# A change to a kernel

A Trainium2 kernel in raw Bass. Each change is traced through the code before it is run; then its result is given, and at the end why.

## The inputs

From the reference program:

~~~python
D_MODEL = 1024
BATCH = 1
SEQ = 1024
DEPTH = 1
N_MEM = 256
HEAD_DIM = 64
N_DIL_HEADS = 8
N_FOX_HEADS = 8
DIL_WIDTH = N_DIL_HEADS * HEAD_DIM
FOX_WIDTH = N_FOX_HEADS * HEAD_DIM
MIX_WIDTH = DIL_WIDTH + FOX_WIDTH
IN_WIDTH = 3 * DIL_WIDTH + 3 * FOX_WIDTH + N_FOX_HEADS
DIL_CONFIGS = ((128, 1), (512, 4), (2048, 16))
BLOCK = 128
N_XATTN_HEADS = 4
XATTN_HEAD_DIM = D_MODEL // N_XATTN_HEADS
D_FF = 4 * D_MODEL
EPS = 1e-6
NEG = -1e30
kernel_name = "hybrid_dilated_fox_block"
_drawn_inputs = setup_inputs
def setup_inputs(seed: int = 0) -> dict:
    key = jax.random.key(seed)
    ks = jax.random.split(key, 16)
    f32 = jnp.float32
    def w(k, shape):
        return jax.random.normal(k, shape, f32) * shape[0] ** -0.5
    def gain(k):
        return 1.0 + 0.05 * jax.random.normal(k, (D_MODEL,), f32)
    return {
        "x": jax.random.normal(ks[0], (BATCH, SEQ, D_MODEL), f32),
        "mem": jax.random.normal(ks[1], (BATCH, N_MEM, D_MODEL), f32),
        "g_mix": gain(ks[2]),
        "w_in": w(ks[3], (D_MODEL, IN_WIDTH)),
        "b_forget": 0.1 * jax.random.normal(ks[4], (N_FOX_HEADS,), f32),
        "w_out": w(ks[5], (MIX_WIDTH, D_MODEL)),
        "g_xattn": gain(ks[6]),
        "g_mem": gain(ks[7]),
        "w_xq": w(ks[8], (D_MODEL, N_XATTN_HEADS * XATTN_HEAD_DIM)),
        "w_xk": w(ks[9], (D_MODEL, N_XATTN_HEADS * XATTN_HEAD_DIM)),
        "w_xv": w(ks[10], (D_MODEL, N_XATTN_HEADS * XATTN_HEAD_DIM)),
        "w_xo": w(ks[11], (N_XATTN_HEADS * XATTN_HEAD_DIM, D_MODEL)),
        "g_mlp": gain(ks[12]),
        "w_up": w(ks[13], (D_MODEL, D_FF)),
        "w_down": w(ks[14], (D_FF, D_MODEL)),
        "g_final": gain(ks[15]),
    }
def setup_inputs(seed=0):
    import zlib
    import numpy as np
    out = dict(_drawn_inputs(seed))
    spreads = {}
    factors = {'b_forget': 2.707, 'g_xattn': 8.0, 'g_mem': 7.854, 'g_mlp': 6.335}
    for name, (base, spread) in spreads.items():
        noise = np.random.default_rng([zlib.crc32(name.encode()), seed]).standard_normal(out[name].shape)
        drawn = base * np.exp(spread * noise) if base else spread * noise
        out[name] = __import__('jax').numpy.asarray(drawn.astype(out[name].dtype))
    for name, factor in factors.items():
        out[name] = (out[name] * factor).astype(out[name].dtype)
    return out
~~~

## The kernel

This version passes the check below. Parts that the changes do not touch are left out, as marked.

~~~python
import math
from contextlib import ExitStack
import numpy as np
import concourse.bass as bass
from concourse import mybir
P = 128
T = 1024
D = 1024
KT = D // P
TT = T // P
HALF = 512
N_MEM = 256
MT = N_MEM // P
HEAD = 64
PAIRS = 8
STEPS = 16
# ... lines 17 to 22 left out
GATE_COL = 6 * PAIRS // 2 * P
KB = 1024
V_, Q_, K_, GATE_ = range(4)
# ... lines 26 to 40 stand in the diff
    total = PRODUCTS * len(PAIR_TILES) if has_next else 0
    order = []
    done = early = 0
    complete = None
    for u in range(STEPS):
        if u + 1 < STEPS or has_next:
            order.append(("QK", u + 1))
# ... lines 48 to 79 stand in the diff
           ("T", 2), ("O", 0, 0), ("N", 4), ("S", 5),
           ("T", 3), ("O", 0, 1), ("N", 5), ("S", 6),
           ("T", 4), ("O", 1, 0), ("N", 6), ("S", 7),
# ... lines 83 to 92 stand in the diff
    ALU, ACT, AX = mybir.AluOpType, mybir.ActivationFunctionType, mybir.AxisListType
    x_t = x[0].rearrange("(t p) d -> t p d", p=P)
# ... lines 95 to 97 left out
        return w.rearrange("(k p) n -> p k n", p=P)
# ... lines 99 to 104 stand in the diff
    act_hi = at("act_hi", [P, KT, T], f32r, 0)
    act_lo = at("act_lo", [P, KT, T], f32r, 32)
# ... lines 107 to 113 stand in the diff
    rstd0 = at("rstd0", [P, 2], f32, 96.8125)
# ... lines 115 to 117 left out
    x_neg = at("x_neg", [P, 3, X_HEADS], f32, 97.0625)
# ... lines 119 to 125 stand in the diff
    raw = [at(f"raw{i}", [P, 1024], f32, 122 + 4 * i) for i in range(2)]
    sets = [[134 + 32 * a + 16 * h for h in range(2)] for a in range(2)]
    qhl = [[at(f"qhl{a}{h}", [P, T], f32r, sets[a][h]) for h in range(2)] for a in range(2)]
# ... lines 129 to 147 stand in the diff
    a_gain = at("a_gain", [P, D], f32, 174)
    c_hn = [at(f"c_hn{i}", [P, D], f32, 174 + 4 * i) for i in range(2)]
    c_gain = at("c_gain", [P, D], f32, 182)
# ... lines 151 to 167 left out
    with ExitStack() as ctx:
        def sem(name):
            return ctx.enter_context(nc.semaphore(name))
        psS = [ctx.enter_context(nc.psum_tensor(f"psS{i}", [P, 1024], f32)) for i in range(2)]
        psG = [ctx.enter_context(nc.psum_tensor(f"psG{i}", [P, HALF], f32)) for i in range(2)]
        psO = ctx.enter_context(nc.psum_tensor("psO", [P, 2, HALF], f32))
        psX = [psS[0][:], psS[1][:], psO[:].rearrange("p a n -> p (a n)")]
        consts_loaded = sem("consts_loaded")
        b_loaded = sem("b_loaded")
# ... lines 177 to 187 stand in the diff
        gate_lo_done = sem("gate_lo_done")
# ... lines 189 to 195 left out
        tile_done = sem("tile_done")
# ... lines 197 to 214 stand in the diff
        n_var = sem("n_var")
# ... lines 216 to 231 left out
        sq_out = sem("sq_out")
# ... lines 233 to 245 stand in the diff
        def pair_slot(par, chunk):
            return (3 * (1 - par) + chunk) % 2
        OUT_SLOTS = (3, 4, 5, 6, 0, 1, 2, 7)
# ... lines 249 to 256 stand in the diff
                i = (0, 0, 0, 0, 1, 0, 1, 0)[m]
# ... lines 258 to 260 left out
        C_OUT, C_XK, C_XV, C_XQ, C_XO, C_MLP = 0, 8, 16, 24, 32, 40
        G_OUT = B_TILES
# ... lines 263 to 265 left out
        G_PV = G_XQ + 2 * KT
# ... lines 267 to 279 stand in the diff
            return w[:, :, c:c + P]
        @block.sync
        def _(sp):
            def gain(i, dst, g):
                sp.dma_start(dst[:], g.rearrange("(a d) -> a d", a=1).to_broadcast([P, D])).then_inc(gain_loaded[i], 16)
            def raw_pair(p, j, col=None):
                src = w_in_k[:, :, bass.ds(col, P)] if col is not None else pair_cols(w_in_k, p, j)
                if not isinstance(p, int) or 3 * p + j:
                    sp.wait_ge(lo_done, p * 3 + j)
                    sp.sem_inc(raw_gate, 1)
                sp.dma_start(raw[0][:].rearrange("p (k n) -> p k n", n=P), src).then_inc(rawB, 16)
# ... lines 291 to 321 left out
            def pair_loads(it, p, par):
# ... lines 323 to 331 left out
                if not static:
                    raw_pair(p + 2, V_, v_col)
                    raw_pair(p + 2, Q_, ((p + 2) // 4) * 1024 + (p + 2) * P)
                    if par == 1:
                        sp.wait_ge(max_done, p * 16 + 16)
                        sp.dma_start(mask[:], masks_c[bass.ds(turn, 1), :, :].rearrange("o p n -> (o p) n")).then_inc(mask_loaded, 16)
# ... lines 338 to 343 left out
            def rows(r):
                return r[:].rearrange("p (k n) -> p k n", n=HALF)
            def cols(r):
# ... lines 347 to 369 stand in the diff
            out_block(7)
# ... lines 371 to 377 left out
            for m in range(8):
                raw_block(C_XO + m, m % 2, two_rows(w_xo_k, m // 4, m % 4), rows)
                if m == 5:
                    sp.wait_ge(tile_done, G_XO)
# ... lines 382 to 388 left out
            sp.wait_ge(tile_done, G_MLP + (GROUPS - 1) * MLP_TILES + 8)
            gain(4, f_gain, g_final)
            for t in range(TT):
                sp.wait_ge(n_hn, N_F + t + 1)
# ... lines 393 to 398 stand in the diff
                n = len(parts)
                for k, (sh, sl, mh, ml) in enumerate(parts):
                    nc.tensor.matmul(dst, sh, mh, start=(k == 0), stop=False)
                    nc.tensor.matmul(dst, sh, ml, start=False, stop=False)
                    mm = nc.tensor.matmul(dst, sl, mh, start=False, stop=(k == n - 1))
# ... lines 404 to 406 left out
            def proj(j, chunk, half, r0, r1, slots):
                for r in range(r0, r1):
                    k, part = divmod(r, 3)
# ... lines 410 to 413 left out
                    mm = nc.tensor.matmul(psG[j % 2][:], a, b, start=(r == 0), stop=(r == 23))
                    if r == 23:
                        mm.then_inc(tile_done, 1)
            def scores(par, h, qb, u):
                n = (qb + 1) * P
                rows_q = slice(qb * P, (qb + 1) * P)
                for c in range(0, n, HALF):
                    dst = psS[u % 2][:, c:min(n, c + HALF)]
# ... lines 422 to 441 left out
            for j, (chunk, half) in enumerate(FIRST_TILES):
# ... lines 443 to 450 left out
                if j >= 2:
                    pe.wait_ge(tile_out, j - 1)
# ... lines 453 to 459 left out
            pe.wait_ge(tile_out, PRO_TILES - 1)
            scores(0, 0, 0, 0)
            def out_product(t, r):
                k, part = divmod(r, 3)
# ... lines 464 to 476 stand in the diff
                    kind, u = ev[0], ev[1]
                    h, qb = STEP[u % STEPS]
                    if kind == "T":
                        pe.wait_ge(exp_done, p * 16 + (u + 1))
                        for b in range(qb + 1):
                            mm = nc.tensor.transpose(psS[u % 2][:, b * P:(b + 1) * P], S_of(u)[:, b * P:(b + 1) * P], ident[:])
# ... lines 483 to 518 stand in the diff
                        chunk, half = PAIR_TILES[j]
                        if r0 == 0:
                            pe.wait_ge(tile_out, body_tile(p, j - 2))
                            if half == 0:
                                pe.wait_ge(lo_done, p * 3 + (3 + chunk + 1))
# ... lines 524 to 537 stand in the diff
                    return 64 * ((p + 1) // 2 + 1)
                return (p + (2 + par)) * 32
            with pe.Fori(0, 3) as it:
# ... lines 541 to 544 left out
            def token_tile(psum, t, slots4):
                parts = []
                for k in range(KT):
                    i = slots4[k // 2]
                    cs = slice((k % 2) * HALF, (k % 2 + 1) * HALF)
                    tok = slice(t * P, (t + 1) * P)
                    parts.append((act_hi[:, k, tok], act_lo[:, k, tok], w_hi[i][:, cs], w_lo[i][:, cs]))
                return split_products(psum[:], parts)
            def residual_product(g0, block0, w_slots, n0, hn, halves, before):
                for half in halves:
                    for t in range(TT):
# ... lines 556 to 559 left out
                        pe.wait_ge(tile_out, g - 1)
# ... lines 561 to 583 stand in the diff
                if t == 1:
# ... lines 585 to 701 left out
        def _(act):
# ... lines 703 to 733 left out
            def qk_hi_out(j, chunk, half, a):
                tok = slice(half * HALF, (half + 1) * HALF)
                for h in range(2):
                    src = psG[j % 2][h * HEAD:(h + 1) * HEAD, :]
                    places = (qhl[a][h][0:HEAD, tok], qb_[a][h][0:HEAD, tok]) if chunk == Q_ else \
# ... lines 739 to 742 left out
            for j, (chunk, half) in enumerate(FIRST_TILES):
                if chunk in (Q_, K_) and j < PRO_TILES - 1:
                    act.wait_ge(tile_done, j + 1)
                    qk_hi_out(j, chunk, half, 0)
                if chunk == V_ and half == 1:
                    act.wait_ge(tile_out, 5)
# ... lines 749 to 751 left out
                    act.wait_ge(gate_act, 2)
# ... lines 753 to 763 stand in the diff
                    i, n = raw_of(m)
# ... lines 765 to 788 stand in the diff
                    elif kind == "tile" and PAIR_TILES[u][0] != V_ and u != LAST:
                        act.wait_ge(tile_done, body_tile(p, u))
                        qk_hi_out(u, *PAIR_TILES[u], 1 - par)
                    ahead = SPLIT_AT.get((kind, u))
                    if ahead and has_next and (splits or ahead < 3):
                        act.wait_ge(tile_done, body_tile(p, {1: -1, 2: 1, 3: 4}[ahead]))
                        split_hi(w_hi[pair_slot(par, ahead)][:], raw[0][:], hi_done, (rawB, p * 48 + 16 * (ahead + 2)))
            with act.Fori(0, 3) as it:
                for par in range(2):
# ... lines 798 to 806 stand in the diff
            sq(N_M + 1, m_in[:], (m_loaded[1], 16))
# ... lines 808 to 914 left out
        def _(dve):
            def lo_part(dst, src, hi, sem_):
                nc.vector.tensor_tensor(dst, src, hi.bitcast(f32), ALU.subtract).then_inc(sem_, 1)
# ... lines 918 to 944 left out
            def later_lo(m, slot):
                block_lo(B_BLOCKS + m, slot, raw[raw_of(m)[0]])
            def tile_rest(j, chunk, half, a, hi_count):
# ... lines 948 to 950 left out
                else:
                    dve.wait_ge(qk_hi, hi_count)
                    for h in range(2):
                        src = psG[j % 2][h * HEAD:(h + 1) * HEAD, :]
# ... lines 955 to 962 left out
            for t in range(TT + 2):
# ... lines 964 to 976 left out
                if t == TT:
                    dve.wait_ge(tile_done, 1)
# ... lines 979 to 987 stand in the diff
# ... lines 988 to 990 left out
                dve.wait_ge(tile_done, j + 1)
                if chunk == GATE_:
                    nc.vector.tensor_scalar(gate_z[:, half * HALF:(half + 1) * HALF], psG[j % 2][0:8, :], b_col[:], None,
                                            ALU.add).then_inc(tile_out, 1)
# ... lines 995 to 998 left out
                if j == 5:
# ... lines 1000 to 1007 left out
                    nc.vector.tensor_copy(cum_hi[:], cum[:]).then_inc(gate_dve, 1)
                    dve.wait_ge(gate_dve, 4)
                    nc.vector.tensor_tensor(cum_lo[:], cum[:], cum_hi[:].bitcast(f32), ALU.subtract).then_inc(gate_dve, 1)
                    dve.wait_ge(gate_dve, 5)
                    nc.vector.tensor_scalar(gate_z[:], cum_hi[:].bitcast(f32), -1.0, None, ALU.mult).then_inc(gate_dve, 1)
                    nc.vector.tensor_scalar(gate_e[:], cum_lo[:].bitcast(f32), -1.0, None, ALU.mult).then_inc(gate_dve, 1)
            def max_step(u, value):
                n = KEY_BLOCKS[u % STEPS] * P
                dve.wait_ge(qk_done, value)
                dve.sem_inc(max_gate, 1)
                nc.vector.tensor_tensor_reduce(out=S_of(u), in0=psS[u % 2][:, 0:n], in1=mask[:, T - n:T], scale=-1.0,
# ... lines 1019 to 1033 stand in the diff
                    h, qb = STEP[u % STEPS]
                    if kind == "QK":
                        if u == STEPS and splits and par == 1:
# ... lines 1037 to 1050 stand in the diff
                        if u != LAST:
                            tile_rest(u, chunk, half, 1 - par, p * 4 + (4 + QK_COUNT.get(u, 0)))
                    elif kind == "Y":
                        y_split(u)
                    elif kind == "last":
# ... lines 1056 to 1066 stand in the diff
            with dve.Fori(0, 3) as it:
                for par in range(2):
                    pair_dve(it, it * 2 + par, par, True, True)
            pair_dve(3, 6, 0, True, False)
            pair_dve(3, 7, 1, False, False)
# ... lines 1072 to 1080 stand in the diff
                if t in (2, 3, 4, 5):
                    later_lo(C_OUT + 2 + t, OUT_SLOTS[2 + t])
# ... lines 1083 to 1085 left out
            dve.wait_ge(x_loaded[TT - 1], 32)
# ... lines 1087 to 1090 left out
                norm_lo(N_M + t, mT_lo[:, :, t * P:(t + 1) * P], mT_hi[:, :, t * P:(t + 1) * P])
# ... lines 1092 to 1099 stand in the diff
                    if t >= 2:
                        norm_lo(n - 2, act_tile(act_lo, t - 2), act_tile(act_hi, t - 2))
                    if t < tiles:
                        norm_scale(n, X[:, t, :], hn[n % 2], gain_t, (gain_sem, 16), (n_tr, n - 1))
# ... lines 1104 to 1234 left out
    ident = np.eye(P, dtype=np.float32)
# ... lines 1236 to 1245 left out
def kernel(**inputs):
# ... lines 1247 to 1250 left out
    for name in _INS:
        a = np.ascontiguousarray(inputs[name])
        arrays[f"in_{name}_dram"] = a
        args.append(nc.dram_tensor(f"in_{name}_dram", a.shape, mybir.dt.from_np(a.dtype), kind="ExternalInput").ap())
    for name, a in _shape_constants().items():
        arrays[f"const_{name}_dram"] = a
        args.append(nc.dram_tensor(f"const_{name}_dram", a.shape, mybir.dt.from_np(a.dtype), kind="ExternalInput").ap())
    args.append(nc.dram_tensor("out_0_dram", (1, T, D), mybir.dt.float32, kind="ExternalOutput").ap())
# ... lines 1259 to 1261 left out
~~~

## The check

Each version is built for the chip and then run in the instruction-level simulator with its race detector on. The run must end, and the outputs must be finite and agree with the reference within bounds. A version can fail by a data race, a semaphore race, a deadlock, NaN or inf, wrong values, a read of memory that it has not written, or a refusal by the build. The simulator fills memory that was never written with NaN and refuses most reads of bytes that still belong to an earlier tile. The race detector takes semaphore waits and drains, with what follows from them, as order. Queue order serves between TensorE's matmuls and transposes, except in the row-tile case below; on another engine it does not order a compute instruction's write after an earlier compute instruction's read, whatever the distance. It also counts as data races, when nothing orders them, two engines on one PSUM bank and 32-partition quadrant, reads included; two matmuls from different row tiles of one tiling mode into one bank and quadrant; and two Pool instructions in which different Q7 cores both read or both write the same 16 partitions, the cores being counted from each operand's start partition. A wait on an engine's compute instruction covers its earlier compute instructions. Most reads of SBUF or PSUM bytes last written under another tensor's name are refused, padding included.

## Change 1, to the kernel above

~~~diff
--- before.py
+++ after.py
@@ -26,15 +26,22 @@
 PAIR_TILES = ((V_, 0), (V_, 1), (Q_, 0), (K_, 0), (Q_, 1), (K_, 1))
 FIRST_TILES = ((V_, 0), (Q_, 0), (K_, 0), (GATE_, 0), (GATE_, 1), (V_, 1), (Q_, 1), (K_, 1))
 PRODUCTS = 3 * KT
-KEY_BLOCKS = (1, 2, 3, 8, 1, 8, 2, 7, 4, 7, 3, 6, 4, 6, 5, 5)
-STEP = tuple((KEY_BLOCKS[:u].count(n), n - 1) for u, n in enumerate(KEY_BLOCKS))
-S_BLOCKS = 11
+Q_TILES = ((0, 0), (1, 0), (0, 3), (0, 1), (1, 3), (1, 1), (0, 2), (1, 2))
+N_Q_TILES = len(Q_TILES)
+STEP = tuple((h, 2 * i + odd) for h, i in Q_TILES for odd in range(2))
+KEY_BLOCKS = tuple(qb + 1 for _, qb in STEP)
+S_BLOCKS = 15
+PT_BLOCKS = 22
+PT_SIZE = tuple(4 * i + 3 for _, i in Q_TILES)
+def pt_start(j):
+    return 0 if j % 2 == 0 else PT_BLOCKS - PT_SIZE[j]
 def gaps():
     room = []
     for u in range(STEPS):
         n, n1 = KEY_BLOCKS[u], KEY_BLOCKS[(u + 1) % STEPS]
-        first = 1.0 + 0.15 * n
-        room += [first, max(0.2, 2.3 + 0.18 * n1 - 0.07 * n - first)]
+        scores = 0.24 * (1 + (n1 > 4)) + 0.11 * n1
+        outputs = 0.12 * 2 * PT_SIZE[u // 2 - 1] / 2 if u % 2 == 0 and u else 0.0
+        room.append(max(0.3, 1.1 + 0.3 * n - outputs) + max(0.0, 0.3 + 0.11 * n1 - scores))
     return room
 def pair_steps(has_next):
     room = gaps()
@@ -48,32 +55,37 @@
         order.append(("T", u))
         if u in VT_STEPS and has_next:
             order.append(("VT", VT_STEPS.index(u)))
+        if u == STEPS - 1:
+            order.append(("RT", 0))
         if u == 0:
             order.append(("last", len(PAIR_TILES) - 1))
+        if u and u % 2 == 0:
+            order.append(("PV", u // 2 - 1))
         if complete is not None:
             order.append(("tile", complete))
             complete = None
-        for part in range(2):
-            upto = round(total * sum(room[:2 * u + part + 1]) / sum(room))
-            while done < upto:
-                j, r0 = divmod(done, PRODUCTS)
-                r1 = min(PRODUCTS, r0 + upto - done)
-                order.append(("G", j, r0, r1))
-                if r1 == PRODUCTS:
-                    complete = j
-                done += r1 - r0
-            if not has_next:
-                if u in Y_STEPS:
-                    order.append(("Y", 2 * Y_STEPS.index(u) + part))
-                elif u > Y_STEPS[-1] and part == 0:
-                    upto = round(EARLY_PRODUCTS * (u - Y_STEPS[-1]) / (STEPS - 1 - Y_STEPS[-1]))
-                    while early < upto:
-                        t, r0 = divmod(early, Y_PRODUCTS)
-                        r1 = min(Y_PRODUCTS, r0 + upto - early)
-                        order.append(("P", t, r0, r1))
-                        early += r1 - r0
-            if part == 0:
-                order.append(("PV", u))
+        upto = round(total * sum(room[:u + 1]) / sum(room))
+        while done < upto:
+            j, r0 = divmod(done, PRODUCTS)
+            r1 = min(PRODUCTS, r0 + upto - done)
+            order.append(("G", j, r0, r1))
+            if r1 == PRODUCTS:
+                if complete is not None:
+                    order.append(("tile", complete))
+                complete = j
+            done += r1 - r0
+        if not has_next:
+            if u in Y_STEPS:
+                order.append(("Y", Y_STEPS.index(u)))
+            if u > Y_STEPS[-1]:
+                upto = round(EARLY_PRODUCTS * (u - Y_STEPS[-1]) / (STEPS - 1 - Y_STEPS[-1]))
+                while early < upto:
+                    t, r0 = divmod(early, Y_PRODUCTS)
+                    r1 = min(Y_PRODUCTS, r0 + upto - early)
+                    order.append(("P", t, r0, r1))
+                    early += r1 - r0
+        if u == STEPS - 1:
+            order.append(("PV", N_Q_TILES - 1))
     return order
 X_STEPS = [("S", 0), ("S", 1), ("N", 0), ("S", 2), ("N", 1), ("Q",), ("N", 2),
            ("T", 0), ("T", 1), ("S", 3), ("S", 4), ("N", 3),
@@ -83,10 +95,10 @@
            ("T", 5), ("O", 1, 1), ("N", 7),
            ("T", 6), ("O", 2, 0), ("T", 7), ("O", 2, 1), ("O", 3, 0), ("O", 3, 1)]
 Q_LAST = ((0, 0), (1, 0), (0, 1), (1, 1))
-Y_STEPS = (1, 2, 3, 4, 5, 6, 7, 8)
+Y_STEPS = (2, 3, 4, 5, 6, 7, 8)
 Y_PRODUCTS = 3 * (PAIRS - 1)
-EARLY_PRODUCTS = 2 * Y_PRODUCTS - 4
-VT_STEPS = (8, 10)
+EARLY_PRODUCTS = 2 * Y_PRODUCTS
+VT_STEPS = (6, 10)
 def hybrid_layer(nc, x, mem, g_mix, w_in, b_forget, w_out, g_xattn, g_mem, w_xq, w_xk, w_xv, w_xo,
                  g_mlp, w_up, w_down, g_final, ident_c, masks_c, bias_c, out):
     f32, f32r = mybir.dt.float32, mybir.dt.float32r
@@ -99,6 +111,8 @@
     w_in_k, w_out_k, w_xq_k, w_xk_k, w_xv_k, w_xo_k, w_up_k = map(
         k_rows, (w_in, w_out, w_xq, w_xk, w_xv, w_xo, w_up))
     bias_rows = nc.dram_tensor("bias_rows", (2 * PAIRS, 8, T), f32).ap()
+    y_rows = nc.dram_tensor("y_rows", (PAIRS, P, T), f32).ap()
+    inv_rows = nc.dram_tensor("inv_rows", (PAIRS, 2 * TT, P), f32).ap()
     base = 16 * KB + 448
     def at(name, shape, dt, kb):
         return nc.alloc_sbuf_tensor_at(name, shape, dt, offset=base + int(kb * KB))
@@ -107,7 +121,6 @@
     X = at("X", [P, TT, D], f32, 64)
     ident = at("ident", [P, P], f32, 96)
     row_max = at("row_max", [P, 2], f32, 96.5)
-    row_sum = at("row_sum", [P, 2], f32, 96.5625)
     sum_sq = at("sum_sq", [P, 2], f32, 96.625)
     var = at("var", [P, 2], f32, 96.6875)
     std = at("std", [P, 2], f32, 96.75)
@@ -119,7 +132,7 @@
     x_sum = at("x_sum", [P, 3, X_HEADS], f32, 97.125)
     x_inv = at("x_inv", [P, 3, X_HEADS], f32, 97.1875)
     b_col = at("b_col", [8, 1], f32, 97.25)
-    row_inv = at("row_inv", [P, 2], f32, 97.3125)
+    row_sum = [at(f"row_sum{i}", [P, P], f32, kb) for i, kb in enumerate((97.375, 93.5))]
     slot_kb = [98, 106, 114, 134, 142, 150, 158, 166]
     w_hi = [at(f"w_hi{i}", [P, 1024], f32r, kb) for i, kb in enumerate(slot_kb)]
     w_lo = [at(f"w_lo{i}", [P, 1024], f32r, kb + 4) for i, kb in enumerate(slot_kb)]
@@ -129,19 +142,25 @@
     khh = [[at(f"khh{a}{h}", [P, T], f32r, sets[a][h] + 4) for h in range(2)] for a in range(2)]
     qb_ = [[at(f"qb{a}{h}", [HEAD + 4, T], f32r, sets[a][h] + 8) for h in range(2)] for a in range(2)]
     klb = [[at(f"klb{a}{h}", [HEAD + 4, T], f32r, sets[a][h] + 12) for h in range(2)] for a in range(2)]
-    V = [at(f"V{a}", [P, TT, P], f32, kb) for a, kb in enumerate((198, 118))]
-    vT = at("vT", [P, T], f32, 114)
-    S = at("S", [P, S_BLOCKS * P], f32, 202)
-    pT = at("pT", [P, T], f32, 126)
+    V = [at(f"V{a}", [P, TT, 2, P], f32r, kb) for a, kb in enumerate((198, 114))]
+    vT = at("vT", [P, T], f32, 126)
+    pT_hi = at("pT_hi", [P, PT_BLOCKS, P], f32r, 64)
+    pT_lo = at("pT_lo", [P, PT_BLOCKS, P], f32r, 75)
+    S = at("S", [P, S_BLOCKS * P], f32, 86)
+    y_out = [at(f"y_out{i}", [HEAD, 2 * P], f32, 94 + i) for i in range(2)]
+    o_low = at("o_low", [HEAD, 2 * P], f32, 206)
+    inv_T = at("inv_T", [P, P], f32, 207)
     mask = at("mask", [P, T], f32, 130)
-    first_k = (at("first_k_hi", [P, 1024], f32r, 118), at("first_k_lo", [P, 1024], f32r, 126))
+    y_raw = [at(f"y_raw{i}", [P, T], f32, 98 + 8 * i) for i in range(2)]
+    y_inv = [at(f"y_inv{i}", [P, T], f32, 102 + 8 * i) for i in range(2)]
+    first_k = (at("first_k_hi", [P, 1024], f32r, 114), at("first_k_lo", [P, 1024], f32r, 118))
     raw_first = [at(f"raw_first{i}", [P, 1024], f32, 198 + 4 * i) for i in range(2)]
     gate_raw = at("gate_raw", [P, 1024], f32, 178)
     gate_hi = at("gate_hi", [P, 1024], f32r, 182)
     gate_lo = at("gate_lo", [P, 1024], f32r, 186)
     gate_z = at("gate_z", [8, T], f32, 190)
     gate_e = at("gate_e", [8, T], f32, 194)
-    cum = at("cum", [8, T], f32, 202)
+    cum = at("cum", [8, T], f32, 174)
     cum_hi = at("cum_hi", [8, T], f32r, 166)
     cum_lo = at("cum_lo", [8, T], f32r, 170)
     a_hn = [at(f"a_hn{i}", [P, D], f32, 166 + 4 * i) for i in range(2)]
@@ -177,11 +196,11 @@
         bias_stored = sem("bias_stored")
         gain_loaded = [sem(f"gain_loaded{i}") for i in range(5)]
         x_loaded = [sem(f"x_loaded{i}") for i in range(TT)]
-        x_rest = [sem(f"x_rest{i}") for i in range(2)]
         m_loaded = [sem(f"m_loaded{i}") for i in range(MT)]
         rawB = sem("rawB_loaded")
         raw_first_loaded = [sem(f"raw_first_loaded{i}") for i in range(2)]
         rawC = [sem(f"rawC_loaded{i}") for i in range(2)]
+        sums_set = sem("sums_set")
         gate_zeroed = sem("gate_zeroed")
         gate_loaded = sem("gate_loaded")
         gate_hi_done = sem("gate_hi_done")
@@ -197,18 +216,27 @@
         tile_out = sem("tile_out")
         qk_done = sem("qk_done")
         vt_done = sem("vt_done")
+        vt_hi = sem("vt_hi")
         vt_out = sem("vt_out")
         qk_hi = sem("qk_hi")
         raw_gate = sem("raw_gate")
         max_gate = sem("max_gate")
         max_done = sem("max_done")
         exp_done = sem("exp_done")
+        tr_done = sem("tr_done")
+        pT_hi_done = sem("pT_hi_done")
+        pT_lo_done = sem("pT_lo_done")
+        pv_done = sem("pv_done")
+        o_low_out = sem("o_low_out")
+        o_out = sem("o_out")
+        sums_turned = sem("sums_turned")
         inv_done = sem("inv_done")
-        tr_done = sem("tr_done")
-        pT_done = sem("pT_done")
-        pv_done = sem("pv_done")
-        o_out = sem("o_out")
-        yt_done = sem("yt_done")
+        inv_free = sem("inv_free")
+        inv_stored = sem("inv_stored")
+        y_free = sem("y_free")
+        y_stored = sem("y_stored")
+        y_loaded = [sem(f"y_loaded{i}") for i in range(2)]
+        y_scaled = sem("y_scaled")
         y_hi = sem("y_hi")
         y_lo = sem("y_lo")
         n_sq = sem("n_sq")
@@ -233,13 +261,16 @@
         out_stored = [sem(f"out_stored{i}") for i in range(2)]
         PRO_TILES = len(FIRST_TILES)
         B_TILES = PRO_TILES + 7 * len(PAIR_TILES)
+        def pt_places(part, u):
+            first, n, even = pt_start(u // 2), KEY_BLOCKS[u], 1 - u % 2
+            return part[:, first + even:first + even + 2 * n - 1:2, :]
         def S_of(u):
             n = KEY_BLOCKS[u % STEPS]
             first = 0 if u % 2 == 0 else S_BLOCKS - n
             return S[:, first * P:(first + n) * P]
         QK_COUNT = {j: n + 1 for n, j in enumerate(j for j, (chunk, _) in enumerate(PAIR_TILES) if chunk != V_)}
         LAST = len(PAIR_TILES) - 1
-        SPLIT_AT = {("T", 2): 1, ("PV", 6): 2, ("PV", 13): 3}
+        SPLIT_AT = {("T", 1): 1, ("T", 6): 2, ("T", 14): 3}
         B_BLOCKS = 3 * PAIRS
         def body_tile(p, j):
             return p * len(PAIR_TILES) + (PRO_TILES + j + 1)
@@ -249,8 +280,6 @@
         XO_SLOTS = (3, 4, 2, 1, 0, 5, 6, 7)
         X_SLOTS = (3, 4)
         MLP_SLOTS = XO_SLOTS
-        LAST_COL = (PAIRS - 1) * P
-        Y_PARTS = 2 * TT + 2
         OUT_STEPS = (1, 4, 7, 10)
         def raw_of(m):
             if m < 8:
@@ -267,13 +296,14 @@
         G_XO = G_PV + 2 * KT
         G_MLP = G_XO + 2 * TT
         MLP_TILES = 8 + 2 * TT
-        def y_part(e):
-            if e < 2 * TT:
-                t, part = divmod(e, 2)
-                n = 4 - part
-                return psG[part][:, 0:n * P].rearrange("p (k t) -> p k t", t=P), slice(4 * part, 4 * part + n), slice(t * P, (t + 1) * P)
-            i = e - 2 * TT
-            return psS[i][:, 0:HALF], PAIRS - 1, slice(i * HALF, (i + 1) * HALF)
+        def sums_region(par):
+            return psS[0][par * 32:par * 32 + 2 * TT, HALF:HALF + P]
+        def v_region(region):
+            return psS[region][:, HALF:2 * HALF].rearrange("p (b h d) -> p b h d", h=2, d=HEAD)
+        def out_bank(t):
+            if t in (2, 3, 4, 5):
+                return psS[(t - 2) // 2][:, (t % 2) * HALF:(t % 2 + 1) * HALF]
+            return psG[t % 2][:]
         block = ctx.enter_context(nc.Block())
         def pair_cols(w, p, j):
             c = (p // 4) * 3 * HALF + {V_: 2, Q_: 0, K_: 1}[j] * HALF + (p % 4) * P
@@ -347,23 +377,35 @@
                 return r[:].rearrange("p (k n) -> p k n", n=P)
             def out_block(m):
                 if m == 4:
-                    sp.wait_ge(pv_done, PAIRS * STEPS)
+                    sp.wait_ge(pv_done, PAIRS * N_Q_TILES)
                 else:
                     before = max([n for n in range(m) if raw_of(n)[0] == raw_of(m)[0]], default=-1)
                     sp.wait_ge(lo_done, B_BLOCKS + before + 1)
                 sp.dma_start(rows(raw[raw_of(m)[0]]), two_rows(w_out_k, m // 4, m % 4)).then_inc(rawC[raw_of(m)[0]], 16)
+            def y_load(k):
+                i = k % 2
+                sp.wait_ge(y_stored, 16 * N_Q_TILES * (k + 1))
+                sp.wait_ge(inv_stored, 16 * (k + 1))
+                if k == 0:
+                    sp.wait_ge(tile_done, body_tile(PAIRS - 2, -1))
+                if k >= 2:
+                    sp.wait_ge(y_lo, k - 1)
+                sp.dma_start(y_raw[i][:], y_rows[k]).then_inc(y_loaded[i], 16)
+                for h in range(2):
+                    inv = inv_rows[k, h * TT:(h + 1) * TT, :].rearrange("(a q) n -> a (q n)", a=1)
+                    sp.dma_start(y_inv[i][h * HEAD:(h + 1) * HEAD, :], inv.to_broadcast([HEAD, T])).then_inc(y_loaded[i], 16)
             out_block(0)
-            for t in range(TT):
-                sp.wait_ge(yt_done, 2 * t + 2)
-                sp.dma_start(X[:, t, 0:LAST_COL], x_t[t][:, 0:LAST_COL]).then_inc(x_loaded[t], 16)
-                if t in (1, 4, 6):
-                    out_block({1: 1, 4: 2, 6: 3}[t])
+            for k in range(PAIRS - 1):
+                y_load(k)
+                if k in (1, 3, 6):
+                    out_block({1: 1, 3: 2, 6: 3}[k])
             out_block(5)
             out_block(4)
-            for i in range(2):
-                sp.wait_ge(yt_done, 2 * TT + i + 1)
-                for t in range(4 * i, 4 * i + 4):
-                    sp.dma_start(X[:, t, LAST_COL:D], x_t[t][:, LAST_COL:D]).then_inc(x_rest[i], 16)
+            y_load(PAIRS - 1)
+            for t in range(TT):
+                if t == 0:
+                    sp.wait_ge(pv_done, PAIRS * N_Q_TILES)
+                sp.dma_start(X[:, t, :], x_t[t]).then_inc(x_loaded[t], 16)
             gain(2, m_gain, g_mem)
             sp.dma_start(m_in[:], mem_t[0]).then_inc(m_loaded[0], 16)
             out_block(6)
@@ -393,6 +435,37 @@
                 sp.dma_start(out_t[t], f_hn[t % 2][:]).then_inc(out_stored[t % 2], 16)
             for i in range(2):
                 sp.wait_ge(out_stored[i], 16 * TT // 2)
+        @block.gpsimd
+        def _(pool):
+            pool.sem_inc(y_free, 2)
+            pool.sem_inc(inv_free, 1)
+            def pair_pool(p, par, has_next):
+                for ev in pair_steps(has_next):
+                    kind, u = ev[0], ev[1]
+                    if kind == "PV":
+                        h, i = Q_TILES[u]
+                        rows = y_rows[bass.ds(p, 1), h * HEAD:(h + 1) * HEAD, i * 2 * P:(i + 1) * 2 * P]
+                        pool.wait_ge(o_out, p * N_Q_TILES + (u + 1))
+                        pool.dma_start(rows.rearrange("o d n -> (o d) n"), y_out[u % 2][:]).then_inc(y_stored, 16)
+                        pool.wait_ge(y_stored, p * (16 * N_Q_TILES) + 16 * (u + 1))
+                        pool.sem_inc(y_free, 1)
+                    elif kind == "RT":
+                        rows = inv_rows[bass.ds(p, 1), :, :]
+                        pool.wait_ge(inv_done, p + 1)
+                        pool.dma_start(rows.rearrange("o q n -> (o q) n"), inv_T[par * 32:par * 32 + 2 * TT, :]).then_inc(inv_stored, 16)
+                        pool.wait_ge(inv_stored, p * 16 + 16)
+                        pool.sem_inc(inv_free, 1)
+                    elif kind == "Y":
+                        y_scale(u)
+            def y_scale(k):
+                pool.wait_ge(y_loaded[k % 2], 48 * (k // 2 + 1))
+                nc.gpsimd.tensor_tensor(y_raw[k % 2][:], y_raw[k % 2][:], y_inv[k % 2][:], ALU.mult).then_inc(y_scaled, 1)
+            with pool.Fori(0, 3) as it:
+                for par in range(2):
+                    pair_pool(it * 2 + par, par, True)
+            pair_pool(6, 0, True)
+            pair_pool(7, 1, False)
+            y_scale(PAIRS - 1)
         @block.tensor
         def _(pe):
             def split_products(dst, parts, last_inc=None):
@@ -464,13 +537,15 @@
                 tok, cs = slice(t * P, (t + 1) * P), slice((k % 2) * HALF, (k % 2 + 1) * HALF)
                 hi, lo = w_hi[OUT_SLOTS[k // 2]][:, cs], w_lo[OUT_SLOTS[k // 2]][:, cs]
                 a, b = ((act_hi, hi), (act_hi, lo), (act_lo, hi))[part]
-                return nc.tensor.matmul(psG[t % 2][:], a[:, k, tok], b, start=(r == 0), stop=(r == PRODUCTS - 1))
+                return nc.tensor.matmul(out_bank(t), a[:, k, tok], b, start=(r == 0), stop=(r == PRODUCTS - 1))
             def early_products(t, r0, r1):
                 for r in range(r0, r1):
-                    if r == 0:
-                        pe.wait_ge(y_lo, 2 * TT - 1 + t)
+                    if t == 0 and r % 3 == 0:
+                        pe.wait_ge(y_lo, r // 3 + 1)
                     if t == 0 and r % 6 == 0:
                         pe.wait_ge(lo_done, B_BLOCKS + C_OUT + r // 6 + 1)
+                    if r == 0:
+                        pe.wait_ge(tile_out, body_tile(PAIRS - 2, -1))
                     out_product(t, r)
             def pair_pe(p, par, has_next):
                 for ev in pair_steps(has_next):
@@ -483,36 +558,25 @@
                         mm.then_inc(tr_done, 1)
                     elif kind == "QK":
                         if u >= 2:
-                            pe.wait_ge(pT_done, p * 16 + (u - 1))
+                            pe.wait_ge(pT_lo_done, p * 16 + (u - 1))
                         if u == STEPS:
                             pe.wait_ge(tile_out, body_tile(p, 3))
                             pe.wait_ge(bias_loaded[1 - par], bias_count(p, par))
                             scores(1 - par, 0, 0, u)
                         else:
-                            if u == 3:
+                            if u == 4:
                                 pe.wait_ge(tile_out, body_tile(p, -1))
-                                pe.wait_ge(vt_out, p * 2 + 2)
-                            elif u == 14 and has_next:
+                            elif u == VT_STEPS[0] + 2 and has_next:
+                                pe.wait_ge(vt_out, p * 2 + 3)
+                            elif u == VT_STEPS[1] + 2 and has_next:
                                 pe.wait_ge(vt_out, p * 2 + 4)
                             scores(par, h, qb, u)
-                    elif kind == "Y":
-                        t, part = divmod(u, 2)
-                        if u == 0:
-                            pe.wait_ge(o_out, p * 16)
-                            pe.wait_ge(tile_out, body_tile(p, -1))
-                        if u >= 2:
-                            pe.wait_ge(y_lo, u - 1)
-                        for b in range(4 - part):
-                            k = 4 * part + b
-                            mm = nc.tensor.transpose(psG[part][:, b * P:(b + 1) * P], X[:, t, k * P:(k + 1) * P], ident[:])
-                        mm.then_inc(yt_done, 1)
+                    elif kind == "RT":
+                        nc.tensor.transpose(psS[0][:, HALF:HALF + P], row_sum[par][:], ident[:]).then_inc(sums_turned, 1)
                     elif kind == "P":
                         early_products(*ev[1:])
                     elif kind == "VT":
-                        if u == 0:
-                            pe.wait_ge(tile_out, body_tile(p, 1))
-                        else:
-                            pe.wait_ge(vt_out, p * 2 + 3)
+                        pe.wait_ge(tile_out, body_tile(p, u))
                         v_transposes(u, 0)
                     elif kind == "G":
                         j, r0, r1 = ev[1:]
@@ -524,14 +588,19 @@
                         slot = pair_slot(par, chunk)
                         proj(j, 0, half, r0, r1, [(w_hi[slot], w_lo[slot])])
                     elif kind == "PV":
+                        (h, i), first = Q_TILES[u], pt_start(u)
                         if u == 0:
                             pe.wait_ge(vt_out, p * 2 + 2)
-                        pe.wait_ge(pT_done, p * 16 + (u + 1))
+                        pe.wait_ge(pT_lo_done, p * 16 + (2 * u + 2))
                         if u >= 2:
-                            pe.wait_ge(o_out, p * 16 + (u - 1))
-                        for b in range(qb + 1):
-                            mm = nc.tensor.matmul(psO[:, u % 2, 0:HEAD], pT[:, b * P:(b + 1) * P],
-                                                  V[par][:, b, h * HEAD:(h + 1) * HEAD], start=(b == 0), stop=(b == qb))
+                            pe.wait_ge(o_out, p * N_Q_TILES + (u - 1))
+                        for b in range(2 * i + 2):
+                            n = 1 if b == 2 * i + 1 else 2
+                            places = slice(first + 2 * b, first + 2 * b + n)
+                            for part in (pT_hi, pT_lo):
+                                mm = nc.tensor.matmul(psO[:, u % 2, 0:n * P], V[par][:, b, h, :],
+                                                      part[:, places, :].rearrange("p b n -> p (b n)"),
+                                                      start=(b == 0 and part is pT_hi), stop=(n == 1 and part is pT_lo))
                         mm.then_inc(pv_done, 1)
             def bias_count(p, par):
                 if isinstance(p, int):
@@ -561,23 +630,14 @@
                         token_tile(psG[g % 2], t, w_slots[4 * half:4 * half + 4]).then_inc(tile_done, 1)
                         if half and t >= 2:
                             norm_tr(n0 + t - 2, hn[(n0 + t) % 2])
-            def last_y_transposes(i):
-                pe.wait_ge(o_out, PAIRS * STEPS - (3, 0)[i])
-                pe.wait_ge(pT_done, PAIRS * STEPS - 1 + i)
-                for b in range(4):
-                    mm = nc.tensor.transpose(psS[i][:, b * P:(b + 1) * P], X[:, 4 * i + b, LAST_COL:D], ident[:])
-                mm.then_inc(yt_done, 1)
-            last_y_transposes(0)
-            early_products(1, EARLY_PRODUCTS - Y_PRODUCTS, Y_PRODUCTS)
-            last_y_transposes(1)
+            pe.wait_ge(inv_done, PAIRS)
+            for t in (2, 3, 4, 5):
+                early_products(t, 0, Y_PRODUCTS)
+            pe.wait_ge(y_lo, PAIRS)
             for t in range(TT):
-                if t == 0:
-                    pe.wait_ge(y_lo, 2 * TT + 1)
-                if t == TT // 2:
-                    pe.wait_ge(y_lo, Y_PARTS)
-                if t >= 2:
-                    pe.wait_ge(tile_out, G_OUT + t - 1)
-                for r in range(Y_PRODUCTS if t < 2 else 0, PRODUCTS):
+                if t >= 6:
+                    pe.wait_ge(tile_out, G_OUT + t - 5)
+                for r in range(Y_PRODUCTS if t < 6 else 0, PRODUCTS):
                     mm = out_product(t, r)
                 mm.then_inc(tile_done, 1)
             def before_out(half, t):
@@ -753,11 +813,18 @@
                     nc.scalar.activation(gate_e[:], gate_e[:], ACT.Ln, bias=1.0).then_inc(gate_act, 1)
                 if chunk == Q_ and half == 1:
                     split_hi(w_hi[1][:], raw[0][:], hi_done, (rawB, 32))
-            def exp_step(u, value):
+            def exp_step(u, value, par):
                 act.wait_ge(max_done, value)
+                h, qb = STEP[u % STEPS]
+                at_ = h * TT + qb
                 nc.scalar.activation(S_of(u), S_of(u), ACT.Exp, bias=row_max[:, u % 2:u % 2 + 1], scale=-1.0,
-                                     accum_out=row_sum[:, u % 2:u % 2 + 1]).then_inc(exp_done, 1)
-            exp_step(0, 1)
+                                     accum_out=row_sum[par][:, at_:at_ + 1]).then_inc(exp_done, 1)
+            def v_hi(i, a, region, value):
+                act.wait_ge(vt_done, value)
+                nc.scalar.activation(V[a][:, 4 * i:4 * i + 4, :, 0:HEAD], v_region(region), ACT.Copy).then_inc(vt_hi, 1)
+            for i in range(2):
+                v_hi(i, 0, i, i + 1)
+            exp_step(0, 1, 0)
             act.wait_ge(cum_stored, 64)
             def block_hi(m, slot, value=None, i=None):
                 if m is not None:
@@ -765,24 +832,29 @@
                     value = 16 * n
                 act.wait_ge(rawC[i], value)
                 nc.scalar.activation(w_hi[slot][:], raw[i][:], ACT.Copy).then_inc(hi_done, 1)
-            def y_hi_out(e):
-                act.wait_ge(yt_done, e + 1)
-                src, k, tok = y_part(e)
-                nc.scalar.activation(act_hi[:, k, tok], src, ACT.Copy).then_inc(y_hi, 1)
+            def y_hi_out(k):
+                act.wait_ge(y_scaled, k + 1)
+                nc.scalar.activation(act_hi[:, k, :], y_raw[k % 2][:], ACT.Copy).then_inc(y_hi, 1)
             def pair_act(p, par, has_next, splits):
                 for ev in pair_steps(has_next):
                     kind, u = ev[0], ev[1]
                     if kind == "T":
-                        n = KEY_BLOCKS[u] * P
+                        n = KEY_BLOCKS[u]
                         act.wait_ge(tr_done, p * 16 + (u + 1))
-                        nc.scalar.activation(pT[:, 0:n], psS[u % 2][:, 0:n], ACT.Copy).then_inc(pT_done, 1)
+                        nc.scalar.activation(pt_places(pT_hi, u), psS[u % 2][:, 0:n * P].rearrange("p (b n) -> p b n", n=P),
+                                             ACT.Copy).then_inc(pT_hi_done, 1)
                         if u + 1 < STEPS or has_next:
-                            exp_step(u + 1, p * 16 + (u + 2))
+                            exp_step(u + 1, p * 16 + (u + 2), par if u + 1 < STEPS else 1 - par)
                         if not has_next and u in OUT_STEPS:
                             m = OUT_STEPS.index(u)
                             block_hi(C_OUT + m, OUT_SLOTS[m])
                     elif kind == "Y":
                         y_hi_out(u)
+                    elif kind == "VT":
+                        v_hi(u, 1 - par, 0, p * 2 + (u + 3))
+                    elif kind == "PV":
+                        act.wait_ge(pv_done, p * N_Q_TILES + (u + 1))
+                        nc.scalar.activation(o_low[:], psO[HEAD:P, u % 2, 0:2 * P], ACT.Copy).then_inc(o_low_out, 1)
                     elif kind == "last":
                         act.wait_ge(tile_done, body_tile(p, -1))
                         qk_hi_out(LAST, *PAIR_TILES[LAST], par)
@@ -798,9 +870,10 @@
                     pair_act(it * 2 + par, par, True, True)
             pair_act(6, 0, True, False)
             pair_act(7, 1, False, False)
-            for e in (2 * TT, 2 * TT + 1):
-                y_hi_out(e)
+            y_hi_out(PAIRS - 1)
             for m in range(4, 8):
+                if m < 6:
+                    act.wait_ge(y_lo, PAIRS - 5 + m)
                 block_hi(C_OUT + m, OUT_SLOTS[m])
             sq(N_M, m_in[:], (m_loaded[0], 16))
             root(N_M)
@@ -979,9 +1052,12 @@
                     tile_rest(0, *FIRST_TILES[0], 0, None)
             dve.wait_ge(gate_hi_done, 1)
             lo_part(gate_lo[:], gate_raw[:], gate_hi[:], gate_lo_done)
-            def v_out(i, a, region):
-                nc.vector.tensor_copy(V[a][:, 4 * i:4 * i + 4, :],
-                                      psS[region][:, HALF:2 * HALF].rearrange("p (b d) -> p b d", d=P)).then_inc(vt_out, 1)
+            def v_lo(i, a, region, value):
+                dve.wait_ge(vt_hi, value)
+                bs = slice(4 * i, 4 * i + 4)
+                lo_part(V[a][:, bs, :, HEAD:P], v_region(region), V[a][:, bs, :, 0:HEAD], vt_out)
+            for i in range(2):
+                nc.vector.memset(row_sum[i][:], 1.0).then_inc(sums_set, 1)
             dve.wait_ge(b_loaded, 16)
             for j, (chunk, half) in enumerate(FIRST_TILES):
                 if j == 0:
@@ -1019,15 +1095,13 @@
                                                scalar=3.0e38, op0=ALU.add, op1=ALU.min,
                                                accum_out=row_max[:, u % 2:u % 2 + 1]).then_inc(max_done, 1)
             for i in range(2):
-                dve.wait_ge(vt_done, i + 1)
-                v_out(i, 0, i)
+                v_lo(i, 0, i, i + 1)
             dve.wait_ge(mask_loaded, 16)
             max_step(0, 1)
             dve.wait_ge(cum_stored, 64)
-            def y_split(e):
-                dve.wait_ge(y_hi, e + 1)
-                src, k, tok = y_part(e)
-                lo_part(act_lo[:, k, tok], src, act_hi[:, k, tok], y_lo)
+            def y_split(k):
+                dve.wait_ge(y_hi, k + 1)
+                lo_part(act_lo[:, k, :], y_raw[k % 2][:], act_hi[:, k, :], y_lo)
             def pair_dve(it, p, par, has_next, splits):
                 for ev in pair_steps(has_next):
                     kind, u = ev[0], ev[1]
@@ -1037,14 +1111,17 @@
                             dve.wait_ge(mask_loaded, it * 16 + 32)
                         max_step(u, p * 16 + (u + 1))
                     elif kind == "PV":
-                        i = slice(u % 2, u % 2 + 1)
-                        dve.wait_ge(exp_done, p * 16 + (u + 1))
-                        nc.vector.reciprocal(row_inv[:, i], row_sum[:, i]).then_inc(inv_done, 1)
-                        dve.wait_ge(inv_done, p * 16 + (u + 1))
-                        dve.wait_ge(pv_done, p * 16 + (u + 1))
-                        dst = X[:, qb, bass.ds(p * P + h * HEAD, HEAD)]
-                        nc.vector.tensor_scalar(dst, psO[:, u % 2, 0:HEAD], row_inv[:, i], None,
-                                                ALU.mult).then_inc(o_out, 1)
+                        dve.wait_ge(o_low_out, p * N_Q_TILES + (u + 1))
+                        dve.wait_ge(y_free, p * N_Q_TILES + (u + 1))
+                        for odd in range(2):
+                            at_ = slice((1 - odd) * P, (2 - odd) * P)
+                            e = nc.vector.tensor_tensor(y_out[u % 2][:, odd * P:(odd + 1) * P], psO[0:HEAD, u % 2, at_],
+                                                        o_low[:, at_], ALU.add)
+                        e.then_inc(o_out, 1)
+                    elif kind == "RT":
+                        dve.wait_ge(sums_turned, p + 1)
+                        dve.wait_ge(inv_free, p + 1)
+                        nc.vector.reciprocal(inv_T[par * 32:par * 32 + 2 * TT, :], sums_region(par)).then_inc(inv_done, 1)
                     elif kind == "tile":
                         chunk, half = PAIR_TILES[u]
                         dve.wait_ge(tile_done, body_tile(p, u))
@@ -1056,11 +1133,15 @@
                         dve.wait_ge(tile_done, body_tile(p, -1))
                         tile_rest(LAST, *PAIR_TILES[LAST], par, p * 4 + 4)
                     elif kind == "VT":
-                        dve.wait_ge(vt_done, p * 2 + (u + 3))
-                        v_out(u, 1 - par, 0)
-                    elif kind == "T" and not has_next and u in OUT_STEPS:
-                        m = OUT_STEPS.index(u)
-                        later_lo(C_OUT + m, OUT_SLOTS[m])
+                        v_lo(u, 1 - par, 0, p * 2 + (u + 3))
+                    elif kind == "T":
+                        n = KEY_BLOCKS[u]
+                        dve.wait_ge(pT_hi_done, p * 16 + (u + 1))
+                        lo_part(pt_places(pT_lo, u), psS[u % 2][:, 0:n * P].rearrange("p (b n) -> p b n", n=P),
+                                pt_places(pT_hi, u), pT_lo_done)
+                        if not has_next and u in OUT_STEPS:
+                            m = OUT_STEPS.index(u)
+                            later_lo(C_OUT + m, OUT_SLOTS[m])
                     ahead = SPLIT_AT.get((kind, u))
                     if ahead and has_next and (splits or ahead < 3):
                         block_lo(p * 3 + (3 + ahead), pair_slot(par, ahead), raw[0])
@@ -1072,9 +1153,9 @@
             def add_residual(g, t, half):
                 dve.wait_ge(tile_done, g + 1)
                 cs = slice(half * HALF, (half + 1) * HALF)
-                nc.vector.tensor_tensor(X[:, t, cs], X[:, t, cs], psG[g % 2][:], ALU.add).then_inc(tile_out, 1)
-            for e in (2 * TT, 2 * TT + 1):
-                y_split(e)
+                src = out_bank(t) if g < G_OUT + TT else psG[g % 2][:]
+                nc.vector.tensor_tensor(X[:, t, cs], X[:, t, cs], src, ALU.add).then_inc(tile_out, 1)
+            y_split(PAIRS - 1)
             for t in range(1, TT):
                 dve.wait_ge(x_loaded[t - 1], 32)
                 add_residual(G_OUT + t - 1, t - 1, 0)
@@ -1092,8 +1173,6 @@
             def residual_norm_dve(g0, n0, hn, gain_t, gain_sem, extra, tiles=TT):
                 for t in range(TT):
                     n = n0 + t
-                    if g0 == G_OUT and t % 4 == 0:
-                        dve.wait_ge(x_rest[t // 4], 64)
                     add_residual(g0 + TT + t, t, 1)
                     if t < tiles:
                         norm_var(n)
~~~

### Trace

1. The hunks, in order.
- Constants: a new `Q_TILES` order, `STEP`, `KEY_BLOCKS`, `S_BLOCKS = 15`, `PT_BLOCKS = 22`, `pt_start`.
- `pair_steps`: `RT` after `T` 15; `PV` per query tile, at even u and at the end.
- `Y_STEPS`, `EARLY_PRODUCTS`, `VT_STEPS` change.
- DRAM: `y_rows` and `inv_rows` are added.
- SBUF: `row_sum` becomes two [P, P] tiles; `V` becomes hi/lo; `pT_hi`, `pT_lo`, `S`, `y_out` move into X's bytes; `o_low`, `inv_T`, `y_raw`, `y_inv` are new; `vT`, `first_k`, `cum` move.
- Semaphores: `pT_hi_done`, `pT_lo_done`, `o_low_out`, `sums_turned`, `inv_free`, `y_free`, `y_stored`, `y_loaded`, `y_scaled` and others.
- Helpers `pt_places`, `sums_region`, `v_region`, `out_bank`; `SPLIT_AT`.
- SP: `y_load` and whole-row X loads. Pool: a new block.
- PE: `QK` waits, `RT`, `VT`, `PV`, tail products over `out_bank`.
- ACT: `exp_step` by column, `v_hi`, hi half of pT, `o_low`. DVE: memset of `row_sum`, `v_lo`, lo half of pT, the add, the reciprocal.

2. Space. X's window is 64 to 96 KB: `pT_hi` 22*512 = 11264 B (64 to 75), `pT_lo` 75 to 86, `S` 7680 B (86 to 93.5), `row_sum1` 93.5 to 94, `y_out` 94 to 96. `row_sum0` is 97.375 to 97.875, below slot 0 at 98. The top is `inv_T`, ending at 207.5 KB: 212480 + 16832 = 229312 B, against 224*1024 = 229376 B. It fits.

3. pT slots. Sizes are 3, 3, 15, 7, 15, 7, 11, 11. Neighbours sum to at most 22, so tile j and tile j-1 do not overlap. Tile j overwrites tile j-2. `PV` j-2 stands at u = 2j-2 on PE, before `T` 2j, and ACT waits `tr_done` of that T. For i=3: even u=4 has n=7 and writes blocks first+1, +3, … +13; odd u=5 has n=8 and writes first+0 … +14. `PV` with b=7 takes only first+14. The counts agree and every block read is written.

4. Does ACT overwrite `o_low` for tile u+1 while DVE adds tile u? ACT waits `pv_done`. PE's `PV` u+1 waits `pT_lo_done` at step 2u+3, whose DVE instruction follows DVE's `PV` u event. Tile 7 to the next pair's tile 0 is covered by the lo part of `T` 1. The add has one PSUM input, `psO`, and one SBUF input. This closes.

5. V. `VT` at u=6 and u=10 writes `psS[0]` columns 512 up. Steps 6 and 10 have n=3 and stay in bank 0. QK 8 (n=7) waits `vt_out` p*2+3, and QK 12 waits p*2+4. ACT reads first, then DVE through `vt_hi`. `vT` at 126 shares bytes with `raw[1]`, which block 4 loads only after `pv_done` 64. This closes.

6. DRAM trips. Pool waits `y_stored` after each store before `y_free`; SP's `y_load(k)` waits 128*(k+1) and 16*(k+1). `y_loaded[i]` counts 48 per use, and reuse waits `y_lo` k-1. X loads wait `pv_done` 64, after `y_load(7)` has waited on all `y_out` stores. `RT` of pair 7, which reads `row_sum1`, precedes the last `PV` on PE. This closes.

7. The sums by value. ACT writes `row_sum[par][:, at_:at_+1]` with `at_ = h * TT + qb`, so columns 0 to 15 for either parity. `RT` transposes all 128 columns, so the sums land on partitions 0 to 15. `sums_region(par)` is `psS[0][par * 32:par * 32 + 2 * TT, …]`. For par=0 that is 0 to 15, as wanted. For par=1 it is 32 to 47, which come from columns 32 to 47, set only by `memset(row_sum[i][:], 1.0)`. The reciprocal is then 1, and odd pairs stay undivided by their softmax sums. That is finite, wrong output. It shows only when outputs are compared.

8. Who orders `RT`'s write to `psS[0][:, 512:640]` against the bank's earlier readers? Step 14 is `Q_TILES[7] = (1, 2)`, qb=4, n=5. `T` 14 writes columns 0 to 639 of `psS[0]`, and both ACT and DVE read all of them, 512 to 639 included.
With a next pair, QK 16 precedes `RT` on PE and waits `pT_lo_done` p*16+15, so both readers are done. The next pair's later writer, QK 4 with n=7, waits `tile_out` of the `last` event, which follows the reciprocal on DVE. This closes for pairs 0 to 6.

9. Pair 7 has no QK 16. PE runs QK 15 (wait `pT_lo_done` 126), `T` 14, `PV` 6 (wait `pT_lo_done` 126), some `P`, `T` 15 (wait `exp_done` 128), then `RT` with no wait of its own. The lo part of step 14 brings `pT_lo_done` to 127.
Does `exp_done` 128 cover it? ACT issues `exp_step(15)` after its own copy of step 14, so the ACT read is covered. That exp waits `max_done` 128. On DVE, the u=14 iteration puts `("QK", 15)` before `("T", 14)`, so `max_step(15)` comes before `lo_part(pt_places(pT_lo, 14), psS[0][:, 0:640] …)`. A wait on an engine's instruction covers only earlier ones, so the lo part is left out.

10. Could another PE wait cover it? `P` at u=14 is at t=1 with r above 0, and its `r == 0` wait (`tile_out`) and t=0 waits are passed. `PV` 6's `o_out` wait is for tile 4. `Y` ended at u=8, and `lo_done` for output blocks comes from u=10 or before. The wait on `pT_lo_done` 128 belongs to `PV` 7, which comes after `RT`. The matrix engine therefore writes, and DVE reads, the same bytes of one bank and quadrant, unordered. The Trainium skill's PSUM page names a TensorE write against a VectorE read on one bank and quadrant as a collision, which the chip does not arbitrate.

11. The tail: `inv_done` 8, and `PV` 7's wait on `pT_lo_done` 128 before it, free `psS` for `out_bank(2..5)`. `tile_out` waits from t=6 match reuse of `psG`. Blocks 4 and 5 in slots 0 and 1 wait `y_lo` 7 and 8 before overwriting `y_raw`. No further fault is seen there.

12. Ranking. The missing order in pair 7 exists on every schedule, since no chain of waits joins the lo part of step 14 to `RT`, and the race detector meets it during the run. The undivided odd pairs are also certain, but would be seen only at the comparison. The forecast is a data race on `psS[0]`, with wrong values behind it.

Verdict before the run: it fails with a data race (chance of passing: 3 in 100).

### Result

The version failed with a data race.

~~~text
RaceCondition: Single-core race (core 0)
WRITE(y_raw0_112) without proper synchronization with prior op READ(w_hi0_67) which is PE instruction #2510, but this WRITE is only synchronized with PE instructions through #2489. The current op is SDMA packets on HWDGE queue of SP (qSPDynamicHW) engines 0,1,2,3,4,5,6,7,8,9,10,11,12,13,14,15 (#78 on engine 0).
Prior Instruction I-2409 :  PE Matmult out=[dt.float32@psG0_set:[[512, 128], [1, 512]]] in=[dt.float32r@act_lo_50_set+2048:[[8192, 128], [1, 512]], dt.float32r@w_hi0_67_set+256:[[1024, 128], [1, 128]]] start_tensor_calc=False stop_tensor_calc=False tile_size=(128, 128) tile_position=(0, 0) 
Current Instruction I-370 :  SP DMACopy wait:S[tile_done]>=44 out=[dt.float32@y_raw0_112_set:[[1024, 128], [1, 1024]]] in=[dt.float32@y_rows_set:[[1024, 128], [1, 1024]]] queue=qSPDynamicHW mode=Copy oob_is_err=True cce_op=AluOpType.bypass single_packet=False ant_dge_precooked=True  update:S[y_loaded0]+=16
~~~

## Trying a fix

The message sets the SP load into `y_raw0`, held by `tile_done` 44, against PE #2510's read of `w_hi0`; both start at 98 KB, and #2489 is as far as this WRITE is synchronized with PE. `body_tile(PAIRS - 2, -1)` is 6*6 + 8 + 0 = 44: the prologue's 8 tiles and those of pairs 0 to 5. Pair 6 still projects pair 7 in tiles 45 to 50 from slots 0 and 1. The change's wait in `y_load` is one pair short. It must supply 50, `body_tile(PAIRS - 1, -1)`; waiting at `k == 0` serves both slots, since later loads follow on SP. `early_products` has the same index slip, hidden by QK 4's wait. Steps 7 and 9 name two further faults, mended here: parity columns and an ordered `RT`.

~~~diff
--- before.py
+++ after.py
@@ -388,5 +388,5 @@
                 sp.wait_ge(inv_stored, 16 * (k + 1))
                 if k == 0:
-                    sp.wait_ge(tile_done, body_tile(PAIRS - 2, -1))
+                    sp.wait_ge(tile_done, body_tile(PAIRS - 1, -1))
                 if k >= 2:
                     sp.wait_ge(y_lo, k - 1)
@@ -546,5 +546,5 @@
                         pe.wait_ge(lo_done, B_BLOCKS + C_OUT + r // 6 + 1)
                     if r == 0:
-                        pe.wait_ge(tile_out, body_tile(PAIRS - 2, -1))
+                        pe.wait_ge(tile_out, body_tile(PAIRS - 1, -1))
                     out_product(t, r)
             def pair_pe(p, par, has_next):
@@ -573,4 +573,5 @@
                             scores(par, h, qb, u)
                     elif kind == "RT":
+                        pe.wait_ge(pT_lo_done, p * 16 + 15)
                         nc.tensor.transpose(psS[0][:, HALF:HALF + P], row_sum[par][:], ident[:]).then_inc(sums_turned, 1)
                     elif kind == "P":
@@ -817,5 +818,5 @@
                 act.wait_ge(max_done, value)
                 h, qb = STEP[u % STEPS]
-                at_ = h * TT + qb
+                at_ = par * 32 + h * TT + qb
                 nc.scalar.activation(S_of(u), S_of(u), ACT.Exp, bias=row_max[:, u % 2:u % 2 + 1], scale=-1.0,
                                      accum_out=row_sum[par][:, at_:at_ + 1]).then_inc(exp_done, 1)
~~~

At `tile_done` 50 every projection read of slots 0 and 1 is over. Pair 6 reaches that count without any `y_load`, so no cycle is seen. `RT` waits for count 127 in pair 7, which DVE supplies after `T` 14 without needing `RT`. Odd parity now fills columns 32 to 47, the partitions that `sums_region(1)` reads. The remaining risk is a later race in the output tail or a fault in the left-out lines. Chance of passing: 71 in 100.

The patched version passed the check.

The pass confirms that SP's load, held for 50 tiles, no longer meets a slot reader, and that the patched version's outputs agree; it was not run on a chip. The patch cures the fault and gives up the early loads' overlap with pair 6's projections. The `early_products`, `RT` and column hunks were not run alone. By the code, making `sums_region` return partitions 0 to 15 for both parities would serve as well as the column shift.

## Why change 1 failed

A wait on a count protects a reused buffer only if the counted increments come from that buffer's last reader or from something ordered after it; otherwise the order must come from elsewhere. The rule is the race detector's, by the check's text; the overview page of the Trainium skill also calls unsynchronised concurrent access to the same memory a real hazard.

Before the change nothing was loaded over slots 0 and 1 this early. Their next writers were ACT and DVE, with output blocks 4 and 5 after pair 7, and both had passed the `last` event's wait for the final projection tile. The change brought SP in as a writer that passes no such wait.

SP's other waits do not help. `out_block(0)` waits only `lo_done` 24, likely reached at `("T", 6)` of pair 6, and the store counts concern pair 0. A chip would be harmed too: pair 6's (Q_, 1) products come after the K tile's own wait for `lo_done` 24, so the load can overwrite their weights (chip not run).

The trace in hindsight. Right outcome by a wrong cause: step 12 places the race on `psS[0]`, while the reported one is on a weight slot. Step 6 is false: its "This closes" lists the store waits but omits the `tile_done` wait, one pair short. Step 12's ranking therefore has the wrong race first.

Steps 8 to 10 recount correctly, though the message does not show that race. Step 7 is also right by the code: odd pairs read partitions that hold ones. The failing run reached no comparison, so its effect was not run. The patched version mends both: it adds the wait before the transpose, and it moves the odd parity's sums to columns 32 to 47.

To carry over. When a new buffer is laid over a weight slot and loaded ahead, put numbers into the load's wait and check that it reaches the slot's last reader or a later instruction of the same engine, and include the tiles that one pair projects for the next.
